# A change to a kernel

A Trainium2 kernel in Tile. Each change is traced through the code before it is run; then its result is given, and at the end why.

## The inputs

From the reference program:

~~~python
D_MODEL = 1024
BATCH = 1
SEQ = 512
DEPTH = 1
GRID_W = 64
CTX_LEN = 256
N_ADA = 6
HG_HEADS = 8
HG_DK = 128
HG_DV = 128
HG_CHUNK = 64
CONV_CH = 1024
CONV_K = 31
ATT_HEADS = 8
ATT_KV_HEADS = 4
ATT_GROUP = ATT_HEADS // ATT_KV_HEADS
HEAD_DIM = 128
ROPE_THETA = 10000.0
Q_BLOCK = 128
PEER_HEADS = 8
PEER_NKEYS = 128
PEER_EXPERTS = PEER_NKEYS * PEER_NKEYS
PEER_DQ = 256
PEER_TOPK = 16
PEER_BLOCK = 128
N_BRANCH = 3
EPS = 1e-6
ALPHA = (2 * DEPTH) ** 0.25
BETA = (8 * DEPTH) ** -0.25
IN_SPLITS = (
    ('hg_q', HG_HEADS * HG_DK),
    ('hg_f_fwd', HG_HEADS * HG_DK),
    ('hg_f_bwd', HG_HEADS * HG_DK),
    ('hg_i', HG_HEADS * HG_DV),
    ('hg_g', HG_HEADS * HG_DV),
    ('conv_glu', 2 * CONV_CH),
    ('att_q', ATT_HEADS * HEAD_DIM),
    ('att_k', ATT_KV_HEADS * HEAD_DIM),
    ('att_v', ATT_KV_HEADS * HEAD_DIM),
    ('merge_gate', N_BRANCH * D_MODEL),
)
IN_WIDTH = sum(w for _, w in IN_SPLITS)
_first_inputs = setup_inputs
~~~

The reference program's inputs, by name, type and shape:

~~~text
x: float32 [1, 512, 1024]
c: float32 [1, 1024]
ctx: float32 [1, 256, 1024]
c_ctx: float32 [1024]
w_ada: float32 [1, 1024, 6144]
b_ada: float32 [1, 6144]
w_in: float32 [1, 1024, 12288]
hg_lb_logits: float32 [1, 2, 1024]
hg_norm_g: float32 [1, 128]
w_hg_o: float32 [1, 1024, 1024]
conv_dw: float32 [1, 31, 1024]
conv_b: float32 [1, 1024]
conv_ln_g: float32 [1, 1024]
conv_ln_b: float32 [1, 1024]
w_conv_o: float32 [1, 1024, 1024]
att_qn_g: float32 [1, 128]
att_kn_g: float32 [1, 128]
w_att_o: float32 [1, 1024, 1024]
w_out: float32 [1, 1024, 1024]
ln1_g: float32 [1, 1024]
ln1_b: float32 [1, 1024]
peer_wq: float32 [1, 1024, 2048]
peer_k1: float32 [1, 128, 128]
peer_k2: float32 [1, 128, 128]
peer_u: float32 [1, 16384, 1024]
peer_v: float32 [1, 16384, 1024]
ln2_g: float32 [1, 1024]
ln2_b: float32 [1, 1024]
~~~

## The kernel

This version passes the check below. Parts that the changes do not touch are left out, as marked.

~~~python
from contextlib import ExitStack
import numpy as np
import concourse.bass as bass
import concourse.tile as tile
from concourse import mybir
from concourse.masks import make_identity
F32 = mybir.dt.float32
F32R = mybir.dt.float32r
I32 = mybir.dt.int32
U32 = mybir.dt.uint32
U8 = mybir.dt.uint8
BF16 = mybir.dt.bfloat16
F16 = mybir.dt.float16
GS = 2.0 ** 15
AF = mybir.ActivationFunctionType
ALU = mybir.AluOpType
AX = mybir.AxisListType
PSUM = bass.MemoryType.PSUM
T, TC, D, KT = 512, 256, 1024, 8
NB, NBC = T // 128, TC // 128
H = 8
NCAND = 50
TOPK = 16
EPS = 1e-6
ALPHA = 2 ** 0.25
TINY = float(np.finfo(np.float32).tiny)
LEVELS = (1, 2, 4, 8, 16, 32, 64)
Z_Q, Z_FF, Z_FB, Z_I, Z_G, Z_CA, Z_CG, Z_AQ, Z_AK, Z_AV, Z_MG = 0, 8, 16, 24, 32, 40, 48, 56, 64, 68, 72
# ... lines 29 to 31 left out
    def cols(w, n):
        w = w.reshape(KT, 128, w.shape[-1] // n, n)
        return np.ascontiguousarray(w.transpose(2, 1, 0, 3))
    def part(v):
        return np.ascontiguousarray(v.reshape(-1, 128).T)
# ... lines 37 to 78 left out
def body(tc, I, O):
    nc = tc.nc
    V, A, P, G = nc.vector, nc.scalar, nc.tensor, nc.gpsimd
    def dbg(name, src):
        if name in O:
            nc.sync.dma_start(O[name], src)
    def ap3(t, off, *dims):
        a = t[:]
        return bass.AP(tensor=a.tensor, offset=a.offset + off, ap=[list(a.ap[0])] + [list(d) for d in dims])
    def rowbc(src, n):
        return bass.AP(tensor=src.tensor, offset=src.offset, ap=[[0, 128], [1, n]])
    es = ExitStack()
    const = es.enter_context(tc.tile_pool(name="const", bufs=1))
    wes = ExitStack()
    wp = es.enter_context(tc.tile_pool(name="w", bufs=8))
    pms_ = ExitStack()
    pmm = pms_.enter_context(tc.tile_pool(name="pmm", bufs=3, space=PSUM))
    ident = const.tile([128, 128], F32, name="ident")
    make_identity(nc, ident)
    ones = const.tile([128, 1], F32, name="ones")
    V.memset(ones, 1.0)
    mhalf = const.tile([128, 8], F32, name="mhalf")
    V.memset(mhalf, -0.5)
    def wload(src, subs=(V, V), raw=None):
        raw = wp.tile([128, KT, 128], F32, name="wraw", bufs=3) if raw is None else raw
        nc.sync.dma_start(raw, src)
        his, los = [], []
        for i in range(2):
            r = raw[:, 4 * i:4 * i + 4, :]
            hi = wp.tile([128, 4, 128], F32R, name="whi")
            A.activation(hi, r, AF.Copy)
            lo = wp.tile([128, 4, 128], F32R, name="wlo")
            subs[i].tensor_sub(lo, r, hi.bitcast(F32))
            his.append(hi)
            los.append(lo)
        return his, los
    def split(hi, lo, src):
        A.activation(hi, src, AF.Copy)
        V.tensor_sub(lo, src, hi.bitcast(F32))
    def mm3(out, l, r, first, last):
        (lh, ll), (rh, rl) = l, r
        P.matmul(out, ll, rh, start=first, stop=False)
        P.matmul(out, lh, rl, start=False, stop=False)
        P.matmul(out, lh, rh, start=False, stop=last)
    def projT(out, w, x):
        for k in range(KT):
            mm3(out, [a[k // 4][:, k % 4, :] for a in w], [a[:, k, :] for a in x], k == 0, k == KT - 1)
    def pspow(out, ps, mul, tmp):
        V.tensor_scalar(tmp, ps, mul, EPS, op0=ALU.mult, op1=ALU.add)
        G.tensor_tensor(out, tmp, mhalf[:, :tmp.shape[-1]], op=ALU.pow)
    mod = const.tile([128, 48, 2], F32, name="mod")
    silc = const.tile([128, KT, 2], F32, name="silc")
    bada = const.tile([128, 48], F32, name="bada")
    cc = const.tile([128, KT, 2], F32, name="cc")
    nc.scalar.dma_start(cc, I['cc'])
    nc.scalar.dma_start(bada, I['b_ada'])
    A.activation(silc, cc, AF.Sigmoid)
    V.tensor_mul(silc, silc, cc)
    silp = const.tile([128, KT, 4], F32R, name="silp")
    V.tensor_copy(silp[:, :, 0:2], silc)
    V.tensor_sub(silp[:, :, 2:4], silc, silp[:, :, 0:2].bitcast(F32))
    comb = const.tile([128, 2], F32, name="comb")
    V.tensor_add(comb[:4, :], ident[:4, 0:2], ident[:4, 2:4])
    def ada_src(t, q_):
        return I['w_ada'][t, :, q_ * 2:q_ * 2 + 2, :].rearrange("p k (a e) -> p (k a) e", e=128)
    def ada(t, pool, row, rbufs, weights):
        ps = pmm.tile([128, 512], F32, name="mm")
        for q_ in range(4):
            his, los = weights(q_)
            for i in range(2):
                k = q_ * 2 + i
                hi, lo = [x[i].rearrange("p k e -> p (k e)") for x in (his, los)]
                P.matmul(ps[:4, :], silp[:, k, :], hi, start=k == 0, stop=False)
                P.matmul(ps[:2, :], silp[:, k, 0:2], lo, start=False, stop=k == KT - 1)
            if q_ < 3:
                yield
        row = pool.tile([128, 512], F32, name=row, bufs=rbufs)
        V.tensor_copy(row[:4, :], ps[:4, :])
        yield
        pt = pmm.tile([128, 4, 2], F32, name="mm")
        for i in range(4):
            P.matmul(pt[:, i, :], row[:4, i * 128:(i + 1) * 128], comb[:4, :], start=True, stop=True)
        V.tensor_tensor(mod[:, 4 * t:4 * t + 4, :], pt, bada[:, 4 * t:4 * t + 4, None].to_broadcast([128, 4, 2]), op=ALU.add)
        yield
    es1 = ExitStack()
    es2 = ExitStack()
    xp = es2.enter_context(tc.tile_pool(name="xp", bufs=1))
    xhl = [xp.tile([128, KT, T], F32R, name=n) for n in ("xh", "xl")]
    cxs = ExitStack()
    cx = cxs.enter_context(tc.tile_pool(name="cx", bufs=1))
    chl = [cx.tile([128, KT, TC], F32R, name=n) for n in ("ch", "cl")]
    css = ExitStack()
    cst = css.enter_context(tc.tile_pool(name="cst", bufs=1))
    masks = cst.tile([128, 7, 128], U8, name="masks")
    hgn = cst.tile([128, 1], F32, name="hgn")
    nc.scalar.dma_start(hgn, I['hg_g'])
    dw = cst.tile([128, KT, 31], F32, name="dw")
    nc.scalar.dma_start(dw, I['dw'])
    chan = {}
    for n in ('cb', 'clg', 'clb'):
        chan[n] = cst.tile([128, KT], F32, name=n)
        nc.scalar.dma_start(chan[n], I[n])
    hcs = ExitStack()
    hc = hcs.enter_context(tc.tile_pool(name="hc", bufs=1))
    og = hc.tile([128, H, T], F32, name="og")
    u = hc.tile([128, KT, T], F32, name="u")
    hs = ExitStack()
    hp = hs.enter_context(tc.tile_pool(name="hp", bufs=2))
    psc = hs.enter_context(tc.tile_pool(name="psc", bufs=2, space=PSUM))
    pms = hs.enter_context(tc.tile_pool(name="pms", bufs=3, space=PSUM))
    for half in range(2):
        ks = range(4 * half, 4 * half + 4)
        for t in (half, 2 + half):
            for _ in ada(t, hp, "sg", 2, lambda q_: wload(ada_src(t, q_), (V, V), hp.tile([128, KT, 128], F32, name=("F", "KS", "QP")[q_ % 3]))):
                pass
        V.tensor_scalar(mod[:, 8 + ks[0]:12 + ks[0], :], mod[:, 8 + ks[0]:12 + ks[0], :], 1.0, None, op0=ALU.add)
        for src, hl, j, n in (('xT', xhl, 0, T), ('cT', chl, 1, TC)):
            for k in ks:
                raw = hp.tile([128, T], F32, name="sg")
                nc.scalar.dma_start(raw[:, :n], I[src][:, k, :])
                xm = hp.tile([128, T], F32, name="KM")
                V.tensor_scalar(xm[:, :n], raw[:, :n], mod[:, 8 + k, j:j + 1], mod[:, k, j:j + 1], op0=ALU.mult, op1=ALU.add)
                split(hl[0][:, k, :], hl[1][:, k, :], xm[:, :n])
    mf = hp.tile([128, 7, 128], F32, name="F")
    nc.scalar.dma_start(mf, I['masks'])
    V.tensor_copy(masks, mf)
    lbl = cst.tile([128, 2, H], F32, name="lbl")
    nc.scalar.dma_start(lbl, I['lbl'])
    lbe = cst.tile([128, 2, H], F32, name="lbe")
    V.tensor_sub(lbe, lbl, lbl)
    A.activation(lbe, lbe, AF.Exp)
    lbp = cst.tile([128, 2, H], F32, name="lbp")
    V.reciprocal(lbp, lbe)
    V.tensor_mul(lbp, lbp, lbe)
    lb = cst.tile([128, 2, H], F32, name="lb")
    V.tensor_sub(lb, lbp, lbp)
    omlb = cst.tile([128, 2, H], F32, name="omlb")
    V.tensor_scalar(omlb, lb, -1.0, 1.0, op0=ALU.mult, op1=ALU.add)
    def gates(ps, h, d, f, k, n):
        s = hp.tile([128, T], F32, name="sg")
        A.activation(s[:, :n], ps, AF.Sigmoid)
        V.tensor_scalar(f, s[:, :n], omlb[:, d, h:h + 1], lb[:, d, h:h + 1], op0=ALU.mult, op1=ALU.add)
        V.tensor_scalar(f, f, TINY, None, op0=ALU.max)
        s = hp.tile([128, T], F32, name="sg")
        A.activation(s[:, :n], ps, AF.Sigmoid, scale=-1.0)
        V.tensor_scalar(k, s[:, :n], omlb[:, d, h:h + 1], None, op0=ALU.mult)
    def head(h, Vx, Vc):
        wq, wf, wb, wg = [wload(I['w_in'][z + h]) for z in (Z_Q, Z_FF, Z_FB, Z_G)]
        F = hp.tile([128, 2, T], F32, name="F")
        KS = hp.tile([128, 2, T], F32, name="KS")
        QP = hp.tile([128, 2, T], F32, name="QP")
        KT_ = hp.tile([128, 6, 128], F32, name="KTt")
        S = hp.tile([128, 2, NB, 128], F32, name="S")
        for d, w in ((0, wf), (1, wb)):
            ps = pmm.tile([128, T], F32, name="mm")
            projT(ps[:, :TC], w, chl)
            fc = hp.tile([128, TC], F32, name="fc")
            kc = hp.tile([128, TC], F32, name="kc")
            gates(ps[:, :TC], h, d, fc, kc, TC)
            sc = hp.tile([128, TC + 1], F32, name="scan")
            if d == 0:
                V.memset(sc[:, TC:TC + 1], 1.0)
                V.tensor_tensor_scan(ap3(sc, TC - 1, [-1, TC]), ap3(fc, TC - 1, [-1, TC]), ap3(fc, TC - 1, [-1, TC]),
                                     initial=1.0, op0=ALU.mult, op1=ALU.bypass)
                V.tensor_mul(kc, kc, sc[:, 1:])
            else:
                V.memset(sc[:, 0:1], 1.0)
                V.tensor_tensor_scan(sc[:, 1:], fc, fc, initial=1.0, op0=ALU.mult, op1=ALU.bypass)
                V.tensor_mul(kc, kc, sc[:, :TC])
            pt = pms.tile([128, NBC, 128], F32, name="ms")
            for b in range(NBC):
                P.transpose(pt[:, b, :], kc[:, b * 128:(b + 1) * 128], ident)
            kt = hp.tile([128, NBC, 128], F32, name="kct")
            A.activation(kt, pt, AF.Copy)
            ps = pms.tile([128, 128], F32, name="ms")
            for b in range(NBC):
                P.matmul(ps, kt[:, b, :], Vc[:, b, :], start=b == 0, stop=b == NBC - 1)
            V.tensor_copy(S[:, d, 0 if d == 0 else NB - 1, :], ps)
        for d, w in ((0, wf), (1, wb)):
            ps = pmm.tile([128, T], F32, name="mm")
            projT(ps, w, xhl)
            gates(ps, h, d, F[:, d, :], KS[:, d, :], T)
        ps = pmm.tile([128, T], F32, name="mm")
        projT(ps, wq, xhl)
        s = hp.tile([128, T], F32, name="sg")
        A.activation(s, ps, AF.Sigmoid)
        q = hp.tile([128, T], F32, name="q", bufs=1)
        V.tensor_mul(q, ps, s)
        for d in range(2):
            V.tensor_mul(QP[:, d, :], q, F[:, d, :])
        scT = hp.tile([128, NB, 128], F32, name="scT")
        KM = hp.tile([128, T], F32, name="KM")
        V.tensor_add(KM, KS[:, 0, :], KS[:, 1, :])
        ps = psc.tile([128, NB, 128], F32, name="sc")
# ... lines 273 to 276 left out
        for li, w_ in enumerate(LEVELS):
            n = T // w_
            KM = hp.tile([128, T], F32, name="KM")
            km4 = KM[:].rearrange("p (b x i) -> p b x i", x=2, i=w_)
            A.activation(km4, ap3(KS, 0, [2 * w_, n // 2], [T + w_, 2], [1, w_]), AF.Copy)
            ps = psc.tile([128, NB, 128], F32, name="sc")
# ... lines 283 to 290 left out
            nt = hp.tile([128, 2, n // 2], F32, name=f"tot{w_}", bufs=1)
            V.tensor_tensor(nt, ap3(tot, 0, [n, 2], [2, n // 2]), ap3(tot, 1, [n, 2], [2, n // 2]), op=ALU.mult)
            tot = nt
        for d in range(2):
            pt = pms.tile([128, 3, 128], F32, name="ms")
# ... lines 296 to 299 left out
        for d in range(2):
            for j in range(3):
                b = j if d == 0 else 3 - j
                nb = b + 1 if d == 0 else b - 1
                ps = pms.tile([128, 128], F32, name="ms")
                P.matmul(ps, KT_[:, 3 * d + b - d, :], Vx[:, b, :], start=True, stop=True)
                V.scalar_tensor_tensor(S[:, d, nb, :], S[:, d, b, :], tot[:, d, b:b + 1], ps, op0=ALU.mult, op1=ALU.add)
        oT = pms.tile([128, NB, 128], F32, name="ms")
# ... lines 308 to 312 left out
    def head_out(h, oT, wg):
        sq = hp.tile([128, T], F32, name="sg")
        A.activation(sq, oT, AF.Square)
        st = pms.tile([128, NB], F32, name="ms")
        for b in range(NB):
            P.matmul(st[:, b:b + 1], sq[:, b * 128:(b + 1) * 128], ones, start=True, stop=True)
        t1 = hp.tile([128, NB], F32, name="st1")
        rs = hp.tile([128, NB], F32, name="st2")
        pspow(rs, st, 1.0 / 128, t1)
        ps = pmm.tile([128, T], F32, name="mm")
        projT(ps, wg, xhl)
        s = hp.tile([128, T], F32, name="sg")
        A.activation(s, ps, AF.Sigmoid)
        V.scalar_tensor_tensor(s, ps, hgn, s, op0=ALU.mult, op1=ALU.mult)
        V.tensor_mul(s, oT, s)
        bc = pms.tile([128, NB, 128], F32, name="ms")
# ... lines 329 to 331 left out
    def conv(j):
        wg, wa = [wload(I['w_in'][z + j]) for z in (Z_CG, Z_CA)]
        ps = pmm.tile([128, T], F32, name="mm")
        projT(ps, wg, xhl)
        s = hp.tile([128, T], F32, name="sg")
        A.activation(s, ps, AF.Sigmoid)
        up = hp.tile([128, T + 30], F32, name="up")
        V.memset(up[:, :15], 0.0)
        V.memset(up[:, T + 15:], 0.0)
        ps = pmm.tile([128, T], F32, name="mm")
        projT(ps, wa, xhl)
        V.tensor_mul(up[:, 15:15 + T], ps, s)
        acc = u[:, j, :]
# ... lines 345 to 347 left out
    for h in range(H):
        w = wload(I['w_in'][Z_I + h])
        Vt = []
        for x, n in ((xhl, NB), (chl, NBC)):
            ps = pmm.tile([128, T], F32, name="mm")
            projT(ps[:, :n * 128], w, x)
            iT = hp.tile([128, T], F32, name="sg")
            A.activation(iT[:, :n * 128], ps[:, :n * 128], AF.Copy)
            pt = pms.tile([128, n, 128], F32, name="ms")
            for b in range(n):
                P.transpose(pt[:, b, :], iT[:, b * 128:(b + 1) * 128], ident)
            v = hp.tile([128, n, 128], F32, name=f"V{n}")
            A.activation(v, pt, AF.Copy)
            Vt.append(v)
        st = head(h, *Vt)
        conv(h)
        head_out(h, *st)
    hs.close()
    dbg('og', og)
    dbg('u', u)
    mx = ExitStack()
    mixp = mx.enter_context(tc.tile_pool(name="mixp", bufs=1, side="right"))
    mix = mixp.tile([128, KT, T], F32, name="mix")
    def merge(i, ohl, wname, pool, tmp="ms"):
        for j in range(KT):
            w = wload(I['w_in'][Z_MG + 8 * i + j])
            ps = pmm.tile([128, T], F32, name="mm")
            projT(ps, w, xhl)
            s = pool.tile([128, T], F32, name=tmp, bufs=2)
            A.activation(s, ps, AF.Sigmoid)
            w = wload(I[wname][j])
            ps = pmm.tile([128, T], F32, name="mm")
            projT(ps, w, ohl)
            if i == 0:
                V.tensor_mul(mix[:, j, :], ps, s)
            else:
                V.tensor_mul(s, ps, s)
                G.tensor_add(mix[:, j, :], mix[:, j, :], s)
    ms = ExitStack()
    mp = ms.enter_context(tc.tile_pool(name="mp", bufs=1))
    pst = ms.enter_context(tc.tile_pool(name="pst", bufs=2, space=PSUM))
    ohl = [mp.tile([128, KT, T], F32R, name=n) for n in ("ohi", "olo")]
    for j in range(KT):
        split(ohl[0][:, j, :], ohl[1][:, j, :], og[:, j, :])
    merge(0, ohl, 'w_hg_o', mp)
    def chan_mean(src, scale):
        st = pst.tile([128, NB], F32, name="st")
        for b in range(NB):
            for j in range(KT):
                P.matmul(st[:, b:b + 1], src[:, j, b * 128:(b + 1) * 128], ones, start=j == 0, stop=j == KT - 1)
        return st
    def bcast(cols):
        bc = pst.tile([128, NB, 128], F32, name="bc")
        for b in range(NB):
            P.matmul(bc[:, b, :], cols[:, b:b + 1].to_broadcast([128, 128]), ident, start=True, stop=True)
        return bc
    st = chan_mean(u, None)
    mu = mp.tile([128, NB], F32, name="mu")
    V.tensor_scalar(mu, st, 1.0 / D, None, op0=ALU.mult)
    bc = bcast(mu)
    sq = mp.tile([128, KT, T], F32, name="sq")
# ... lines 409 to 412 left out
    t1 = mp.tile([128, NB], F32, name="lt")
    rs = mp.tile([128, NB], F32, name="lrs")
    pspow(rs, st, 1.0 / D, t1)
    bc = bcast(rs)
    ohl = [mp.tile([128, KT, T], F32R, name=n) for n in ("ohi", "olo")]
    for j in range(KT):
# ... lines 419 to 421 left out
        s = mp.tile([128, T], F32, name="ms", bufs=2)
        A.activation(s, uj, AF.Sigmoid)
        V.tensor_mul(uj, uj, s)
        split(ohl[0][:, j, :], ohl[1][:, j, :], uj)
    merge(1, ohl, 'w_conv_o', mp)
    ms.close()
    hcs.close()
    css.close()
    pms_.close()
    oats = ExitStack()
    oat = oats.enter_context(tc.tile_pool(name="oat", bufs=1)).tile([128, H, T], F32, name="oat")
    ats = ExitStack()
    pmm = ats.enter_context(tc.tile_pool(name="pmm", bufs=2, space=PSUM))
    ap_ = ats.enter_context(tc.tile_pool(name="ap", bufs=2))
    pss = ats.enter_context(tc.tile_pool(name="pss", bufs=2, space=PSUM))
    ppt = ats.enter_context(tc.tile_pool(name="ppt", bufs=2, space=PSUM))
    cosT = ap_.tile([128, T], F32, name="cosT", bufs=1)
    sinT = ap_.tile([128, T], F32, name="sinT", bufs=1)
    swap = ap_.tile([128, 128], F32, name="swap", bufs=1)
    qng = ap_.tile([128, 2], F32, name="qng", bufs=1)
    for t_, n in ((cosT, 'cosT'), (sinT, 'sinT'), (swap, 'swap')):
        nc.scalar.dma_start(t_, I[n])
    nc.scalar.dma_start(qng[:, 0:1], I['att_qn_g'].rearrange("o d -> d o"))
    nc.scalar.dma_start(qng[:, 1:2], I['att_kn_g'].rearrange("o d -> d o"))
    identr = ap_.tile([128, 128], F32R, name="identr", bufs=1)
    V.tensor_copy(identr, ident)
    SC = 128 ** -0.5
    def square(ps, n):
        sq = ap_.tile([128, T], F32, name="asq", bufs=3)
        A.activation(sq[:, :n * 128], ps[:, :n * 128], AF.Square)
        return sq
    def stat(sq, n):
        st = pmm.tile([128, NB], F32, name="mm")
        for b in range(n):
            P.matmul(st[:, b:b + 1], sq[:, b * 128:(b + 1) * 128], ones, start=True, stop=True)
        t1 = ap_.tile([128, NB], F32, name="at", bufs=2)
        rs = ap_.tile([128, NB], F32, name="ars", bufs=5)
        pspow(rs[:, :n], st[:, :n], 1.0 / 128, t1[:, :n])
        return rs
    def rope(out, zg):
        rot = pmm.tile([128, T], F32, name="mm")
        P.matmul(rot, swap, zg, start=True, stop=True)
        r = ap_.tile([128, T], F32, name="asq", bufs=3)
        V.tensor_mul(r, rot, sinT)
        V.tensor_mul(out, zg, cosT)
        V.tensor_add(out, out, r)
    def bcast1(cols, n):
        bc = pmm.tile([128, NB, 128], F32, name="mm")
        for b in range(n):
            P.matmul(bc[:, b, :], cols[:, b:b + 1].to_broadcast([128, 128]), ident, start=True, stop=True)
        return bc[:].rearrange("p b t -> p (b t)")
    NS = NB + NBC
    ET = mybir.EngineType
    manual = {ET.PE, ET.DVE, ET.Activation, ET.Pool}
    order = ExitStack()
    order.enter_context(tc.manual_schedule(engines=manual))
    todo, ready = [], []
    ADA = {0: [4], 1: [5], 2: [6], 3: [7, 8, 9, 10, 11]}
    def want(z, *more):
        todo.extend([(I['w_in'][z], (G, G)) if isinstance(z, int) else (ada_src(z[0], q_), (G, G)) for z in (z,) + more
                     for q_ in range(1 if isinstance(z, int) else 4)])
    want(Z_AK, Z_AQ, Z_AV, Z_AQ + 1)
    for g in range(3):
        want((ADA[g][0],), Z_AK + g + 1, Z_AQ + 2 * g + 2, Z_AV + g + 1, Z_AQ + 2 * g + 3)
    want(*[(t,) for t in ADA[3]])
    def fetch_next(n=3):
        if todo and len(ready) < n:
            ready.append(wload(*todo.pop(0)))
    def feed():
        fetch_next(1)
        return ready.pop(0)
    kTs, Vas = {}, {}
    qT = [ap_.tile([128, T], F32R, name=n, bufs=1) for n in ("qh", "ql")]
    PT = [ap_.tile([128, NS, T], F32R, name=n, bufs=1) for n in ("PTh", "PTl")]
    SEG = ((xhl, NB, 0), (chl, NBC, NB))
    def key(g):
        kT = kTs[g] = [ap_.tile([128, T + TC], F32R, name=n) for n in ("kh", "kl")]
        w = feed()
        zs = []
        for x, n, o_ in SEG:
            ps = pmm.tile([128, T], F32, name="mm")
            for k in range(KT):
                mm3(ps[:, :n * 128], [a[k // 4][:, k % 4, :] for a in w], [a[:, k, :] for a in x], k == 0, k == KT - 1)
                if k == 3 and n == NB:
                    yield
            zg = ap_.tile([128, T], F32, name="zg", bufs=3)
            A.activation(zg[:, :n * 128], ps[:, :n * 128], AF.Copy, scale=qng[:, 1:2])
            zs.append((zg, square(ps, n)))
            yield
        rss = [stat(sq, n) for (x, n, o_), (zg, sq) in zip(SEG, zs)]
        yield
        for (x, n, o_), (zg, sq), rs in zip(SEG, zs, rss):
            k_ = ap_.tile([128, T], F32, name="qT", bufs=2)[:, :n * 128]
            if n == NB:
                rope(k_, zg)
                V.tensor_mul(k_, k_, bcast1(rs, n))
            else:
                V.tensor_mul(k_, zg[:, :n * 128], bcast1(rs, n)[:, :n * 128])
            sl = slice(o_ * 128, (o_ + n) * 128)
            split(kT[0][:, sl], kT[1][:, sl], k_)
            yield
    def value(g):
        Va = Vas[g] = [ap_.tile([128, NS, 128], F32R, name=n) for n in ("vh", "vl")]
        w = feed()
        vs = []
        for x, n, o_ in SEG:
            ps = pmm.tile([128, T], F32, name="mm")
            for k in range(KT):
                mm3(ps[:, :n * 128], [a[k // 4][:, k % 4, :] for a in w], [a[:, k, :] for a in x], k == 0, k == KT - 1)
                if k == 3 and n == NB:
                    yield
            vT = ap_.tile([128, T], F32, name="zg", bufs=3)
            A.activation(vT[:, :n * 128], ps[:, :n * 128], AF.Copy)
            vs.append(vT)
            yield
        for (x, n, o_), vT in zip(SEG, vs):
            pt = pmm.tile([128, NB, 128], F32, name="mm")
            for b in range(n):
                P.transpose(pt[:, b, :], vT[:, b * 128:(b + 1) * 128], ident)
            split(Va[0][:, o_:o_ + n, :], Va[1][:, o_:o_ + n, :], pt[:, :n, :])
            yield
    qs = {}
    def query(h):
        w = feed()
        ps = pmm.tile([128, T], F32, name="mm")
        for k in range(KT):
            mm3(ps, [a[k // 4][:, k % 4, :] for a in w], [a[:, k, :] for a in xhl], k == 0, k == KT - 1)
            if k % 2 and k < KT - 1:
                yield
        zg = ap_.tile([128, T], F32, name="zg", bufs=3)
        A.activation(zg, ps, AF.Copy, scale=qng[:, 0:1])
        sq = square(ps, NB)
        yield
        rs = stat(sq, NB)
        V.tensor_scalar(rs, rs, SC, None, op0=ALU.mult)
        yield
        qt = ap_.tile([128, T], F32, name="qT", bufs=2)
        rope(qt, zg)
        qs[h] = rs, qt
        yield
    def begin(h):
        split(qT[0], qT[1], qs[h][1])
    pb, sb = {}, {}
    def scores(h, b):
        S = sb[b] = pss.tile([128, T + TC], F32, name="S")
        for sl in (slice(0, T), slice(T, T + TC)):
            mm3(S[:, sl], [t_[:, b * 128:(b + 1) * 128] for t_ in qT], [t_[:, sl] for t_ in kTs[h // 2]], True, True)
    def softmax(h, b):
        rs = qs[h][0]
        S = sb.pop(b)
        m = ap_.tile([128, 1], F32, name="smax")
        V.tensor_reduce(m, S, axis=AX.X, op=ALU.max)
        V.tensor_scalar(m, m, rs[:, b:b + 1], -1.0, op0=ALU.mult, op1=ALU.mult)
        p_ = ap_.tile([128, T + TC], F32, name="P")
        sm = ap_.tile([128, 1], F32, name="ssum")
        A.activation(p_, S, AF.Exp, scale=rs[:, b:b + 1], bias=m, accum_out=sm)
        pb[b] = p_, sm
    def norm(h, b):
        p_, sm = pb[b]
        V.reciprocal(sm, sm)
        V.tensor_scalar(p_, p_, sm, None, op0=ALU.mult)
    def turn(b):
        p_ = pb.pop(b)[0]
        for q_ in range(2):
            pt = ppt.tile([128, 3, 128], F32, name="pt")
            for j in range(3):
                c = q_ * 3 + j
                P.transpose(pt[:, j, :], p_[:, c * 128:(c + 1) * 128], ident)
            o_ = [t_[:, q_ * 3:q_ * 3 + 3, b * 128:(b + 1) * 128] for t_ in PT]
            split(o_[0], o_[1], pt)
    def out(h):
        ps = pmm.tile([128, T], F32, name="mm")
        for s_ in range(NS):
            mm3(ps, [t_[:, s_, :] for t_ in Vas[h // 2]], [t_[:, s_, :] for t_ in PT], s_ == 0, s_ == NS - 1)
        A.activation(oat[:, h, :], ps, AF.Copy)
    def run(*gens):
        for g in gens:
            for _ in g:
                pass
    def go(*gens):
        for g in gens:
            next(g, None)
    def slot(n, early=(), late=(), end=(), pre=()):
        h, b = divmod(n, NB)
        if n + 1 < NB * H:
            softmax(*divmod(n + 1, NB))
        go(*pre)
        if n + 2 < NB * H:
            scores(*divmod(n + 2, NB))
        fetch_next()
        norm(h, b)
        if b == 0 and h:
            out(h - 1)
        go(*early)
        fetch_next()
        turn(b)
        go(*late)
        fetch_next()
        go(*end)
    def do(f, *x):
        f(*x)
        yield
    def adas(g):
        for t in ADA[g]:
            yield from ada(t, ap_, "asq", 3, lambda q_: feed())
    for _ in range(3):
        fetch_next()
    k_, qa, v_, qb = key(0), query(0), value(0), query(1)
    go(k_, k_, k_)
    fetch_next()
    go(qa, k_, qa, k_, qa, k_, qa)
    fetch_next()
    go(v_, qa, v_, qa)
    begin(0)
    go(v_)
    fetch_next()
    scores(0, 0)
    go(v_, qb, v_)
    softmax(0, 0)
    scores(0, 1)
    go(qb)
    for g in range(4):
        n = 8 * g
        a_ = adas(g)
        slot(n, (), (qb, qb))
        slot(n + 1, (qb, a_), (qb, a_), (do(begin, 2 * g + 1),))
        if g == 3:
            for i in range(2, 8):
                if i == 6:
                    order.close()
                slot(n + i, (a_,), (a_, a_), (), (a_,))
            run(a_)
            break
        k_, qa, v_ = key(g + 1), query(2 * g + 2), value(g + 1)
        slot(n + 2, (k_, a_), (k_,), (), (a_, a_))
        slot(n + 3, (k_,), (qa, qa))
        slot(n + 4, (), (qa, k_, qa))
        slot(n + 5, (qa, k_), (k_, qa, v_), (do(begin, 2 * g + 2),))
        qb = query(2 * g + 3)
        slot(n + 6, (v_,), (qb,), (), (v_,))
        slot(n + 7, (qb, v_), (v_,))
    out(H - 1)
    V.tensor_scalar(mod[:, 32:40, :], mod[:, 32:40, :], 1.0, None, op0=ALU.add)
    ats.close()
    pmm = wes.enter_context(tc.tile_pool(name="pmm", bufs=3, space=PSUM))
    m2s = ExitStack()
    m2 = m2s.enter_context(tc.tile_pool(name="m2", bufs=1))
    ohl = [m2.tile([128, KT, T], F32R, name=n) for n in ("ohi", "olo")]
    for j in range(KT):
        split(ohl[0][:, j, :], ohl[1][:, j, :], oat[:, j, :])
    merge(2, ohl, 'w_att_o', m2)
    m2s.close()
    oats.close()
    cxs.close()
    es2.close()
    dbg('mix', mix)
    ths = ExitStack()
    thp = ths.enter_context(tc.tile_pool(name="thp", bufs=1))
    thl = [thp.tile([128, KT, T], F32R, name=n) for n in ("th", "tl")]
    ops = ExitStack()
    op = ops.enter_context(tc.tile_pool(name="op", bufs=2))
    x1 = op.tile([128, NB, D], F32, name="x1", bufs=1)
    ptr = ops.enter_context(tc.tile_pool(name="ptr", bufs=3, space=PSUM))
    ohl = [op.tile([128, KT, T], F32R, name=n, bufs=1) for n in ("ohi", "olo")]
    for j in range(KT):
        split(ohl[0][:, j, :], ohl[1][:, j, :], mix[:, j, :])
    mx.close()
    x1p = es1.enter_context(tc.tile_pool(name="x1p", bufs=1, side="right"))
    thd = [x1p.tile([128, KT, T - 128], F32R, name=n) for n in ("thd", "tld")]
    ttok = x1p.tile([128, D], F32, name="ttok")
    x1d = tc.dram_tile([NB, 128, D], F32, name="x1d")
    lnr = [op.tile([128, D], F32, name=n, bufs=1) for n in ("l1g", "l1b")]
    nc.scalar.dma_start(lnr[0], rowbc(I['ln1_g'], D))
    nc.scalar.dma_start(lnr[1], rowbc(I['ln1_b'], D))
    for j in range(KT):
        w = wload(I['w_out'][j])
        ps = pmm.tile([128, T], F32, name="mm")
        projT(ps, w, ohl)
        xr = op.tile([128, T], F32, name="xr")
        nc.scalar.dma_start(xr, I['xT'][:, j, :])
        A.activation(xr, xr, AF.Copy, scale=ALPHA)
        y = op.tile([128, T], F32, name="y")
        V.scalar_tensor_tensor(y, ps, mod[:, 16 + j, 0:1], xr, op0=ALU.mult, op1=ALU.add)
        pt = ptr.tile([128, NB, 128], F32, name="pt")
        for b in range(NB):
            P.transpose(pt[:, b, :], y[:, b * 128:(b + 1) * 128], ident)
        A.activation(x1[:, :, j * 128:(j + 1) * 128], pt, AF.Copy)
    def layer_norm(xb, g_, b_, pool):
        st = pool.tile([128, 2, 6], F32, name="bst")
        for i in range(2):
            V.bn_stats(st[:, i, :], xb[:, i * 512:(i + 1) * 512])
        mv = pool.tile([128, 2], F32, name="bmv")
        V.bn_aggr(mv, st)
        rs = pool.tile([128, 1], F32, name="brs")
        pspow(rs, mv[:, 1:2], 1.0, mv[:, 1:2])
        V.tensor_scalar(xb, xb, mv[:, 0:1], rs, op0=ALU.subtract, op1=ALU.mult)
        V.tensor_mul(xb, xb, g_)
        V.tensor_add(xb, xb, b_)
    for b in range(NB):
        xb = x1[:, b, :]
        layer_norm(xb, lnr[0], lnr[1], op)
        nc.scalar.dma_start(x1d[b], xb)
        for q_ in range(2):
            pt = ptr.tile([128, NB, 128], F32, name="pt")
            for i in range(4):
                j = q_ * 4 + i
                P.transpose(pt[:, i, :], xb[:, j * 128:(j + 1) * 128], ident)
            tf = op.tile([128, 4, 128], F32, name="tf")
            for i in range(4):
                j = q_ * 4 + i
                V.tensor_scalar(tf[:, i, :], pt[:, i, :], mod[:, 32 + j, 0:1], mod[:, 24 + j, 0:1], op0=ALU.mult, op1=ALU.add)
            sl = (slice(None), slice(q_ * 4, q_ * 4 + 4), slice(b * 128, b * 128 + 128))
            split(thl[0][sl], thl[1][sl], tf)
            if b == 0:
                pt = ptr.tile([128, NB, 128], F32, name="pt")
                for i in range(4):
                    P.transpose(pt[:, i, :], tf[:, i, :], ident)
                A.activation(ttok[:, q_ * 512:(q_ + 1) * 512], pt, AF.Copy)
    dbg('x1', x1)
    dbg('ttok', ttok)
    ops.close()
    NS_ = H * TOPK
    TD = T - 128
    HI = 32
    GT = 8
    NA = 28
    NEG = -3.0e38
    order = ExitStack()
    order.enter_context(tc.manual_schedule(engines=manual))
    gap = es1.enter_context(tc.tile_pool(name="gap", bufs=1, side="right"))
    tks = ExitStack()
    tk = tks.enter_context(tc.tile_pool(name="tk", bufs=2))
    psk = tks.enter_context(tc.tile_pool(name="psk", bufs=4, space=PSUM))
    io8 = gap.tile([128, 128, GT], F16, name="io8")
    arun = gap.tile([128, HI, TD], F32, name="gt")
    exf = tk.tile([128, NB, H, TOPK], F32, name="exf", bufs=1)
    gat = tk.tile([128, NB, H, TOPK], F32, name="gat", bufs=1)
    keys = tk.tile([128, 2, 128], F32, name="keys", bufs=1)
    nc.sync.dma_start(keys, I['k12T'])
    iraw = tk.tile([128, 128], F32, name="iraw", bufs=1)
    nc.sync.dma_start(iraw, I['iota'])
    iotaf = tk.tile([128, NCAND, TOPK], F32, name="eq", bufs=4)
    nc.sync.dma_start(iotaf, I['iotac'].rearrange("p (c k) -> p c k", k=TOPK))
    iotac = tk.tile([128, NCAND, TOPK], BF16, name="iotac", bufs=1)
    vrows = I['v'].rearrange("(a b) d -> a b d", b=128)
    UV = {}
    def fetch(item):
        kind, i = item
        src = {'q': I['wq'], 'u': I['uT'], 'v': None}[kind]
        src = vrows[:, i, :] if kind == 'v' else src[i]
        if kind != 'q':
            src = src.rearrange("p (k e) -> p k e", e=128)
        UV[item] = wload(src, SUBS[kind])
    def activations(pool, name, i2, dst):
        ps = pool.tile([128, TD], F32, name=name)
        projT(ps, UV.pop(('u', i2)), thd)
        A.activation(dst, ps, AF.Gelu_apprx_tanh)
    AHEAD = [1, 3, 5]
    items = []
    for h in range(H):
        items += [('q', 2 * h), ('q', 2 * h + 1)]
        if h in AHEAD:
            items += [('u', AHEAD.index(h))]
    items += [('u', i) for i in range(len(AHEAD), NA)]
    SUBS = {'q': (G, G), 'u': (G, G)}
    pos = [0, 0]
    def ahead(n):
        while pos[0] < min(pos[1] + n, len(items)):
            fetch(items[pos[0]])
            pos[0] += 1
    late = []
    def next_item(pool, name):
        if pos[1] == len(items):
            return
        ahead(3)
# ... lines 797 to 800 left out
        else:
            ps = pool.tile([128, T], F32, name=name)
            projT(ps, UV.pop((kind, i)), thl)
            qT = tk.tile([128, T], F32, name="pq")
            A.activation(qT, ps, AF.Copy)
        while late:
            late.pop()()
        if kind == 'q':
            def scores():
                sc = psk.tile([128, NB, 128], F32, name="sk")
                for b in range(NB):
                    P.matmul(sc[:, b, :], qT[:, b * 128:(b + 1) * 128], keys[:, i % 2, :], start=True, stop=True)
                score[i] = sc
            late.append(scores)
    score = {}
    ahead(2)
# ... lines 817 to 821 left out
    def equal(h, b, cf, pay):
        eb = tk.tile([128, NCAND, TOPK], BF16, name="eb", bufs=4)
        V.tensor_tensor(eb, iotac, cf[:, b:b + 1, :].to_broadcast([128, NCAND, TOPK]), op=ALU.is_equal)
        return h, b, eb, pay
    def pick(h, b, eb, pay):
        eq = tk.tile([128, NCAND, TOPK], F32, name="eq", bufs=4)
        G.tensor_tensor(eq, eb, pay[:, b, :, None].to_broadcast([128, NCAND, TOPK]), op=ALU.mult)
        return h, b, eq
    def total(h, b, eq):
        if b % 2:
            V.tensor_reduce(exf[:, b, h, :], eq[:].rearrange("p c k -> p k c"), axis=AX.X, op=ALU.add)
        else:
            for k in range(TOPK):
                ej = tk.tile([128, NCAND], F32, name="ej")
                A.activation(ej, eq[:, :, k], AF.Copy, accum_out=exf[:, b, h, k:k + 1])
    stage = [[], [], []]
    def decodes():
        new, stage[0] = stage[0][:2], stage[0][2:]
        for x in stage[2]:
            total(*x)
        stage[2] = [pick(*x) for x in stage[1]]
        stage[1] = [equal(*x) for x in new]
    def best(a_, i_, src, wk):
        R = range(NB)
        for b in R:
            V.max(a_[:, b, :8], src[:, b, :])
        for b in R:
            V.max_index(i_[:, b, :8], a_[:, b, :8], src[:, b, :])
        for b in R:
            V.match_replace(out=wk[:, b, :], in_to_replace=a_[:, b, :8], in_values=src[:, b, :], imm_value=NEG)
        for b in R:
            V.max(a_[:, b, 8:], wk[:, b, :])
        for b in R:
            V.max_index(i_[:, b, 8:], a_[:, b, 8:], wk[:, b, :])
    def best_keys(h, s_, vv, ix):
        wk = tk.tile([128, NB, 128], F32, name="wk", bufs=1)
        best(vv[:, s_], ix[:, s_], score.pop(2 * h + s_), wk)
    next_item(pmm, "mm")
    for h in range(H):
        vv = tk.tile([128, 2, NB, TOPK], F32, name="vv")
        ii = tk.tile([128, 2, NB, TOPK], F32, name="ii")
        ix = tk.tile([128, 2, NB, TOPK], U32, name="ix")
        next_item(pmm, "mm")
        best_keys(h, 0, vv, ix)
        decodes()
        for _ in range(2 if h in AHEAD else 1):
            next_item(pmm, "mm")
        best_keys(h, 1, vv, ix)
        decodes()
        V.tensor_copy(ii, ix)
        V.tensor_scalar(ii[:, 0], ii[:, 0], 128.0, None, op0=ALU.mult)
        cand = tk.tile([128, NB, NCAND], F32, name="cand")
        pay = tk.tile([128, NB, NCAND], F32, name="pay")
# ... lines 875 to 883 left out
        ci = tk.tile([128, NB, TOPK], U32, name="ci")
        best(top, ci, cand, cand)
        cf = tk.tile([128, NB, TOPK], BF16, name="cf")
        V.tensor_copy(cf, ci)
        stage[0] += [(h, b, cf, pay) for b in range(NB)]
    TR = [3, 2, 2, 2]
    for n in TR[:2]:
        for _ in range(n):
            next_item(pmm, "mm")
        decodes()
    sm = tk.tile([128, NB, H], F32, name="gsum", bufs=1)
# ... lines 895 to 897 left out
    V.tensor_reduce(sm, gat, axis=AX.X, op=ALU.add)
    V.reciprocal(sm, sm)
    V.tensor_tensor(gat, gat, sm[:, :, :, None].to_broadcast([128, NB, H, TOPK]), op=ALU.mult)
    for n in TR[2:]:
        for _ in range(n):
            next_item(pmm, "mm")
        decodes()
    dbg('exf', exf)
    dbg('gat', gat)
    idx0 = x1p.tile([128, NS_], I32, name="idx0")
    g0 = x1p.tile([128, NS_], F32, name="g0")
    islot = x1p.tile([128, 2, TD], F16, name="islot")
    gslot = x1p.tile([128, 2, TD], F16, name="gslot")
    ei = tk.tile([128, NB - 1, NS_], I32, name="ei", bufs=1)
    V.tensor_copy(ei, exf[:, 1:].rearrange("p b h k -> p b (h k)"))
    e2 = tk.tile([128, 2, NB - 1, NS_], I32, name="e2", bufs=1)
    V.tensor_scalar(e2[:, 0], ei, 7, None, op0=ALU.logical_shift_right)
    V.tensor_scalar(e2[:, 1], ei, 127, None, op0=ALU.bitwise_and)
    ef = tk.tile([128, 2, NB - 1, NS_], F32, name="ef", bufs=1)
    V.tensor_copy(ef, e2)
    for b in range(1, NB):
        pt = psk.tile([128, 3, 128], F32, name="sk")
# ... lines 920 to 924 left out
        gr = tk.tile([128, 128], F32, name="gr")
# ... lines 926 to 929 left out
    V.tensor_copy(g0, gat[:, 0].rearrange("p h k -> p (h k)"))
    tks.close()
    ths.close()
    pes = ExitStack()
    pp = pes.enter_context(tc.tile_pool(name="pp", bufs=2))
    pgs = ExitStack()
    pg = pgs.enter_context(tc.tile_pool(name="pg", bufs=2, space=PSUM))
    ysb = pp.tile([128, D], F32, name="ysb", bufs=1)
    act = pp.tile([128, NS_], F32, name="act", bufs=1)
    class Gates:
        def __init__(self, c, gt, t0, pool):
            self.c, self.gt, self.t0, self.pool, self.ops = c, gt, t0, pool, []
        def onehots(self, u_):
            t1, c = self.t0 + u_ * GT, self.c
            o1 = pp.tile([128, 128, GT], F16, name="o1")
            V.tensor_tensor(o1, io8, islot[:, 0:1, t1:t1 + GT].to_broadcast([128, 128, GT]), op=ALU.is_equal)
            o2 = pp.tile([128, HI, GT], F16, name="o2", bufs=1)
            V.tensor_tensor(o2, io8[:, c * HI:(c + 1) * HI, :], islot[:, 1:2, t1:t1 + GT].to_broadcast([128, HI, GT]),
                            op=ALU.is_equal)
            o3 = pp.tile([128, 2, HI, GT], F16, name="o3")
            V.tensor_tensor(o3, o2[:, None].to_broadcast([128, 2, HI, GT]),
                            gslot[:, :, None, t1:t1 + GT].to_broadcast([128, 2, HI, GT]), op=ALU.mult)
            self.ops.append((o1, o3))
        def products(self, u_):
            if u_ == 0:
                self.ps = self.pool.tile([128, 2 * GT, HI], F32, name="pa")
            o1, o3 = self.ops[u_]
            for i in range(GT):
                for j in range(2):
                    P.matmul(self.ps[:, u_ * GT + i, :], o1[:, :, i], o3[:, j, :, i], start=j == 0, stop=j == 1)
        def copy(self):
            o = self.gt[:, :, self.t0:self.t0 + 2 * GT].rearrange("p i t -> p t i")
            A.activation(o, self.ps, AF.Copy, scale=1.0 / GS)
    steps = TD // (2 * GT)
    def gate_steps(c, pool):
        gt = gap.tile([128, HI, TD], F32, name="gt") if c % 2 else pp.tile([128, HI, TD], F32, name="gt", bufs=1)
        return gt, [Gates(c, gt, 2 * GT * i, pool) for i in range(steps)]
    gt0, build = gate_steps(0, pg)
    def parts():
        while pos[1] < len(items):
# ... lines 970 to 972 left out
            ps = pmm.tile([128, T], F32, name="mm")
            w = UV.pop(('u', i2))
            for k in range(KT):
                mm3(ps[:, :TD], [a[k // 4][:, k % 4, :] for a in w], [a[:, k, :] for a in thd], k == 0, k == KT - 1)
                if k % 2 and k < KT - 1:
                    yield
            A.activation(arun[:, i2, :], ps[:, :TD], AF.Gelu_apprx_tanh)
            yield
    run = parts()
    for x in build:
        for u_ in range(2):
            x.onehots(u_)
            next(run, None)
            x.products(u_)
        x.copy()
    SUBS.update(u=(V, V), v=(V, G))
    ph = {}
    def halves(i2, a_):
        ph[i2] = [pp.tile([128, TD], F32R, name=n) for n in ("ph", "pl")]
        split(ph[i2][0], ph[i2][1], a_)
    def gate(i0, i1):
        V.tensor_mul(gt0[:, i0:i1, :], gt0[:, i0:i1, :], arun[:, i0:i1, :])
# ... lines 995 to 998 left out
    fetch(('v', 1))
    for _ in run:
        pass
    pgs.close()
    wes.close()
    pacc = pes.enter_context(tc.tile_pool(name="pacc", bufs=1, space=PSUM))
    pa = pes.enter_context(tc.tile_pool(name="pa", bufs=2, space=PSUM))
    acc = [pacc.tile([128, 512], F32, name=f"acc{i}") for i in range(2 * (NB - 1))]
    rows = {}
    def row(n):
        if n < 2 * NS_:
            r = pp.tile([128, D], F32, name="raw", bufs=3)
            G.indirect_dma_start(out=r, out_offset=None, in_=I['u'] if n < NS_ else I['v'],
                                 in_offset=bass.IndirectOffsetOnAxis(ap=idx0[:, n % NS_:n % NS_ + 1], axis=0))
            rows[n] = r
# ... lines 1014 to 1016 left out
    def gather_step():
# ... lines 1018 to 1026 left out
        elif s_ == 0:
            V.tensor_scalar(ysb, r, act[:, 0:1], None, op0=ALU.mult)
        else:
            V.scalar_tensor_tensor(ysb, r, act[:, s_:s_ + 1], ysb, op0=ALU.mult, op1=ALU.add)
        row(n + 3 - 1)
        gathered[0] += 1
    NT = 128
    chunk = {0: gt0}
    gates = {}
    budget = [2.7 if i < NA else 4.9 for i in range(NT)]
    GC = 25
    rho = (3 * GC + NS_ * 2.4) / sum(budget) * 1.03
    spent = [0.0, 0.0]
    begun, copies = [], []
    def products():
        while begun:
            x = begun.pop(0)
            x.products(0)
            x.products(1)
            copies.append(x)
    def flush():
        while copies:
            copies.pop(0).copy()
    def gate_step():
        products()
        x = build.pop(0)
        x.onehots(0)
        x.onehots(1)
        begun.append(x)
    for i in range(NT):
        c = i // HI
        if i % HI == 0 and c + 1 < NT // HI:
            chunk[c + 1], build = gate_steps(c + 1, pa)
            built = 0
        spent[0] += budget[i]
        todo = []
        if c + 1 < NT // HI:
            S0 = 0 if c else (NA + 3) // 4
            cb = budget[c * HI:(c + 1) * HI]
            want = min(1.0, sum(cb[S0:i % HI + 1]) / sum(cb[S0:HI - 2])) * steps
# ... lines 1067 to 1075 left out
        def some(n):
            for f in todo[:n]:
                f()
            del todo[:n]
        n = i + 1
        if NA <= n < NT:
            if n + 1 < NT:
                fetch(('u', n + 1))
            a_ = pp.tile([128, TD], F32, name="a")
            ps = pa.tile([128, TD], F32, name="pa")
# ... lines 1086 to 1113 left out
    fin = pp.tile([128, HI, TD], F32, name="gt", bufs=1)[:].rearrange("p i t -> p (i t)")
# ... lines 1115 to 1118 left out
    for q_ in range(2):
        ps = pa.tile([128, 4, 128], F32, name="pa")
# ... lines 1121 to 1123 left out
    for b in range(NB):
        xb, y = fin[3 + b], fin[7 + b]
        nc.sync.dma_start(xb, x1d[b])
        st = pp.tile([128, 2, 6], F32, name="bst")
# ... lines 1128 to 1132 left out
        mv = pp.tile([128, 2], F32, name="bmv")
        V.bn_aggr(mv, st)
        rs = pp.tile([128, 1], F32, name="brs")
# ... lines 1136 to 1146 left out
def kernel(**inputs):
# ... lines 1148 to 1150 left out
    arrays, I = {}, {}
    for name, a in host_layout(inputs).items():
        arrays[f"in_{name}_dram"] = a
        I[name] = nc.dram_tensor(f"in_{name}_dram", a.shape, mybir.dt.from_np(a.dtype), kind="ExternalInput").ap()
    out = nc.dram_tensor("out_0_dram", (NB, 128, D), F32, kind="ExternalOutput").ap()
# ... lines 1156 to 1160 left out
~~~

## The check

Each version is built for the chip and then run in the instruction-level simulator with its race detector on. The run must end, and the outputs must be finite and agree with the reference within bounds. A version can fail by a data race, a semaphore race, a deadlock, NaN or inf, wrong values, a read of memory that it has not written, or a refusal by the build. The simulator fills memory that was never written with NaN and refuses most reads of bytes that still belong to an earlier tile. Tile gives a tile its slot at its first write; tiles of one tag take their slots in the order in which the code first writes them, while other ready work may be reordered; a deadlock over slots is found when the kernel is built.

## Change 1, to the kernel above

~~~diff
--- before.py
+++ after.py
@@ -476,14 +476,17 @@
     order = ExitStack()
     order.enter_context(tc.manual_schedule(engines=manual))
     todo, ready = [], []
-    ADA = {0: [4], 1: [5], 2: [6], 3: [7, 8, 9, 10, 11]}
+    ADA = {0: [4, 6], 1: [5, 7], 2: [8], 3: [9]}
     def want(z, *more):
-        todo.extend([(I['w_in'][z], (G, G)) if isinstance(z, int) else (ada_src(z[0], q_), (G, G)) for z in (z,) + more
-                     for q_ in range(1 if isinstance(z, int) else 4)])
+        todo.extend([(I['w_in'][z], (G, G)) if isinstance(z, int) else (ada_src(z[0], q_), (G, G)) if isinstance(z, tuple) else (z, (V, G))
+                     for z in (z,) + more for q_ in range(4 if isinstance(z, tuple) else 1)])
     want(Z_AK, Z_AQ, Z_AV, Z_AQ + 1)
     for g in range(3):
         want((ADA[g][0],), Z_AK + g + 1, Z_AQ + 2 * g + 2, Z_AV + g + 1, Z_AQ + 2 * g + 3)
+        if g < 2:
+            want((ADA[g][1],))
     want(*[(t,) for t in ADA[3]])
+    want(*[Z_MG + 16 + j for j in range(KT)])
     def fetch_next(n=3):
         if todo and len(ready) < n:
             ready.append(wload(*todo.pop(0)))
@@ -618,6 +621,9 @@
         go(*late)
         fetch_next()
         go(*end)
+    def chain(gens):
+        for g in gens:
+            yield from g
     def do(f, *x):
         f(*x)
         yield
@@ -640,17 +646,35 @@
     softmax(0, 0)
     scores(0, 1)
     go(qb)
+    sg = []
+    def mgate(j):
+        w = feed()
+        ps = pmm.tile([128, T], F32, name="mm")
+        for k in range(KT):
+            mm3(ps, [a[k // 4][:, k % 4, :] for a in w], [a[:, k, :] for a in xhl], k == 0, k == KT - 1)
+            if k % 2 and k < KT - 1:
+                yield
+        s = ap_.tile([128, T], F32, name=("zg", "qT", "asq")[j % 3 if j < 6 else (0, 2)[j - 6]], bufs=(3, 2, 3)[j % 3 if j < 6 else (0, 2)[j - 6]])
+        A.activation(s, ps, AF.Sigmoid)
+        sg.append(s)
+        yield
+    ohl = ([None] * KT, [None] * KT)
     for g in range(4):
         n = 8 * g
         a_ = adas(g)
         slot(n, (), (qb, qb))
         slot(n + 1, (qb, a_), (qb, a_), (do(begin, 2 * g + 1),))
         if g == 3:
+            m_ = chain([mgate(j) for j in range(KT)])
+            for h in range(2):
+                for i, nm in ((0, "kh"), (1, "kl")) if h == 0 else ((0, "vh"), (1, "vl")):
+                    t_ = ap_.tile([128, T + TC] if h == 0 else [128, NS, 128], F32R, name=nm)
+                    ohl[i][h] = t_[:, :T] if h == 0 else t_[:, :NB, :].rearrange("p n e -> p (n e)")
             for i in range(2, 8):
-                if i == 6:
-                    order.close()
-                slot(n + i, (a_,), (a_, a_), (), (a_,))
-            run(a_)
+                slot(n + i, (m_, m_), (m_, m_), (), (a_, m_) if i < 7 else (m_,))
+            for h in range(2):
+                split(ohl[0][h], ohl[1][h], oat[:, h, :])
+            run(a_, m_)
             break
         k_, qa, v_ = key(g + 1), query(2 * g + 2), value(g + 1)
         slot(n + 2, (k_, a_), (k_,), (), (a_, a_))
@@ -658,20 +682,31 @@
         slot(n + 4, (), (qa, k_, qa))
         slot(n + 5, (qa, k_), (k_, qa, v_), (do(begin, 2 * g + 2),))
         qb = query(2 * g + 3)
-        slot(n + 6, (v_,), (qb,), (), (v_,))
-        slot(n + 7, (qb, v_), (v_,))
+        slot(n + 6, (v_, a_), (qb, a_), (), (v_,))
+        slot(n + 7, (qb, v_, a_), (v_, a_), (), (a_,))
+    want(*[I['w_att_o'][j] for j in range(KT)])
     out(H - 1)
+    fetch_next()
+    fetch_next()
     V.tensor_scalar(mod[:, 32:40, :], mod[:, 32:40, :], 1.0, None, op0=ALU.add)
+    PT = [ap_.tile([128, NS, T], F32R, name=n, bufs=1) for n in ("PTh", "PTl")]
+    for h in range(2, H):
+        for i in range(2):
+            ohl[i][h] = PT[i][:, h - 2, :]
+        split(ohl[0][h], ohl[1][h], oat[:, h, :])
+    for j in range(KT):
+        w = feed()
+        ps = pmm.tile([128, T], F32, name="mm")
+        for k in range(KT):
+            mm3(ps, [a[k // 4][:, k % 4, :] for a in w], [a[k] for a in ohl], k == 0, k == KT - 1)
+            if k % 3 == 1:
+                fetch_next()
+        V.tensor_mul(sg[j], ps, sg[j])
+        G.tensor_add(mix[:, j, :], mix[:, j, :], sg[j])
+    order.close()
     ats.close()
+    oats.close()
     pmm = wes.enter_context(tc.tile_pool(name="pmm", bufs=3, space=PSUM))
-    m2s = ExitStack()
-    m2 = m2s.enter_context(tc.tile_pool(name="m2", bufs=1))
-    ohl = [m2.tile([128, KT, T], F32R, name=n) for n in ("ohi", "olo")]
-    for j in range(KT):
-        split(ohl[0][:, j, :], ohl[1][:, j, :], oat[:, j, :])
-    merge(2, ohl, 'w_att_o', m2)
-    m2s.close()
-    oats.close()
     cxs.close()
     es2.close()
     dbg('mix', mix)
@@ -693,6 +728,7 @@
     lnr = [op.tile([128, D], F32, name=n, bufs=1) for n in ("l1g", "l1b")]
     nc.scalar.dma_start(lnr[0], rowbc(I['ln1_g'], D))
     nc.scalar.dma_start(lnr[1], rowbc(I['ln1_b'], D))
+    late = [ada(t, op, "xr", 2, lambda q_, t=t: wload(ada_src(t, q_))) for t in (10, 11)]
     for j in range(KT):
         w = wload(I['w_out'][j])
         ps = pmm.tile([128, T], F32, name="mm")
@@ -719,6 +755,8 @@
         V.tensor_add(xb, xb, b_)
     for b in range(NB):
         xb = x1[:, b, :]
+        for _ in range(3 - b % 2):
+            next(late[b // 2])
         layer_norm(xb, lnr[0], lnr[1], op)
         nc.scalar.dma_start(x1d[b], xb)
         for q_ in range(2):
~~~

### Trace

1. The diff, hunk by hunk.
 - `ADA` becomes `{0: [4, 6], 1: [5, 7], 2: [8], 3: [9]}`. `want` queues second ada rows, then `Z_MG + 16 + j`, in `todo` (tags `wraw`, `whi`, `wlo`).
 - `chain` is a new generator helper.
 - `mgate` uses PSUM tag `mm` and SBUF tags `zg`, `qT`, `asq`. Group 3 takes `kh`, `kl`, `vh`, `vl` tiles for `ohl[.][0..1]`, and `order.close()` moves later.
 - Slots n+6 and n+7 gain `a_` steps (PSUM tag `mm`).
 - The tail queues `w_att_o`, takes new `PTh`/`PTl` tiles, and does the third merge inside the manual schedule.
 - The old `m2` merge is removed, and `oats.close()` moves up.
 - Ada rows 10 and 11 run in the output stage with tag `xr`, stepped in the layer-norm loop.

2. Weight operands. `want` now accepts an int, a tuple or an access pattern; `isinstance(z, tuple)` gives 4 entries and anything else 1. Both kinds of weight load as `[128, KT, 128]`, so `ada`'s `rearrange("p k e -> p (k e)")` is legal on either. No shape refusal arises from handing one weight to the other's consumer.

3. Step counts of `ada`. Its yields are q0, q1, q2 (`if q_ < 3: yield`), then q3 with `V.tensor_copy(row[:4, :], ps[:4, :])`, then `pt` with `mod`: five. `ps = pmm.tile(...)` is first written by q0's matmul and last read by the row copy in step 4. With `[4, 6]`, `yield from` makes the sixth `next` start ada 6 at q0. In group 0, slot 1 gives `a_` two steps, and slot 2 gives two in `pre` and one in `early`: five, so ada 4 is complete. Slot 6's `early` step is therefore the sixth.

4. Does the order of `feed()` match `todo`? For g = 0 the queue after AV+1 holds AQ+3, then the four quarters of ada 6. Slot 6 is `slot(n + 6, (v_, a_), (qb, a_), (), (v_,))`: `pre` v_, `early` v_, a_, `late` qb, a_. The early `a_` calls `feed()` before `qb` has been started, so `ready.pop(0)` gives ada 6 q0 the weights of AQ+3, and `qb` then takes ada 6's q0 weights. These are finite numbers of the right shape, hence a wrong `mod` block and a wrong query head if execution gets that far.

5. Weight slots at that point. `ready` holds at most 3 pairs of halves and one generator holds another weight: 4 × 2 = 8 tiles in `bufs=8`. `v_` finishes with its weight in its third step, just before `a_` feeds, and ada's weight is consumed within the step. The 8 slots suffice here.

6. PSUM slots. The `pmm` in force is `tile_pool(name="pmm", bufs=2, space=PSUM)`, so tag `mm` has two slots. The steps of the other generators need counting.
 - `value`: step 1 is half of segment 0, step 2 the rest and its copy, step 3 segment 1 and its copy, and steps 4 and 5 each take a new `pt = pmm.tile([128, NB, 128], F32, name="mm")`. `v_` gets step 1 in slot 5 late, 2 in slot 6 pre, 3 in slot 6 early, 4 in slot 7 early, 5 in slot 7 late.
 - `query`: step 1 writes `ps` and yields after k = 1, step 2 after k = 3, step 3 after k = 5, and step 4 finishes and reads `ps` for `zg` and `square`. `qb` gets step 1 in slot 6 late, 2 in slot 7 early, and 3 and 4 only in slot 0 late of the next group.

7. Running slots 6 and 7 of g = 0 over the two `mm` slots.
 - Slot 6 pre: v_ step 2 ends segment 0, and its slot is freed by the `vT` copy.
 - Slot 6 early: v_ step 3 writes and frees a slot; a_ q0 then writes its `ps`, call it slot X, held until the row copy.
 - Slot 6 late: qb step 1 writes its `ps` into the other slot, Y; a_ q1 adds into X. Both slots are held.
 - Slot 7 is `slot(n + 7, (qb, v_, a_), (v_, a_), (), (a_,))`. Pre: a_ q2 into X. Since b = 3, `out` is not called. Early: qb step 2 into Y, then v_ step 4, `P.transpose(pt[:, b, :], ...)`, the first write of a third `mm` tile; only after that a_ q3.

8. Can either slot be released before those transposes? X needs `V.tensor_copy(row[:4, :], ps[:4, :])`, which waits for q3's matmuls with `stop=k == KT - 1`; these follow the transposes on TensorE. Y needs qb's `A.activation(zg, ps, ...)`, which waits for k = 7, issued in slot 0 of group 1, later still.

9. Could the scheduler move q3 ahead of the transposes? `tc.manual_schedule(engines=manual)` lists `ET.PE`, and in this version `order.close()` comes after the third merge, so TensorE keeps code order throughout. The Trainium skill's TensorE page also says matmuls start and complete in program order, with only LDWEIGHTS pulled ahead. The transpose waits for a slot that only later TensorE work can free: a cycle. In the earlier version neither slot 6 nor slot 7 had an `a_`, so X was free and `pt` took it.

10. Could another pool supply `pt`? The pools are `pss` 2 × 3072 bytes (two banks each, 4 banks), `ppt` 2 banks and `pmm` 2 banks: the 8 banks of the PSUM page. Tags do not share across pools, so there is no third `mm` slot.

11. The remaining places, briefly. In group 3, slot n+2 `pre` is `(a_, m_)`: a_ takes ada 9 q2, then `mgate(0)` calls `feed()` and gets ada 9 q3, a second mismatch of the kind in step 4. The `mm` count there stays at two: a_'s `ps` is freed at q3 in slot n+3 before `out` in slot n+4. The retained `sg` tiles are zg 3 (j = 0, 3, 6), qT 2 (1, 4) and asq 3 (2, 5, 7), equal to the bufs; ada 9's `asq` row comes in slot n+3, before all three are held. Rows 10 and 11 receive 3 + 2 = 5 steps each, before `mod[:, 40:48]` can be used. The lines of `host_layout` and `next_item` that are left out do not bear on this.

12. Weighing. Two faults stand: weights handed to the wrong consumers (finite wrong values), and a third `mm` tile wanted in group 0, slot 7 while two are held by work that comes later on TensorE. The second does not depend on timing and is met when slots are assigned at build, before any value is compared. The forecast is a deadlock over PSUM slots, with wrong values behind it.

Verdict before the run: it deadlocks (chance of passing: 2 in 100).

### Result

The version deadlocked.

~~~text
DeadlockException: Deadlock detected!
Tile mm_7604 (needed by I-7605, InstMatmult from kernel.py::543) is waiting for a slot of tag 'mm' (without tag= or offset=, a tile's tag is its name) of pool 'pmm' (bufs=2); all of that tag's slots are held by mm_7521, mm_7548.
Tile wraw_7786 (needed by I-7787, InstDMACopy from kernel.py::104) is waiting for a slot of tag 'wraw' (without tag= or offset=, a tile's tag is its name) of pool 'w' (bufs=3); all of that tag's slots are held by wraw_7617, wraw_7650, wraw_7753.
If the tiles on a line above must be live at the same time, raise bufs= for their tag or give some of them another tag.
  line 1194, in kernel: with tile.TileContext(nc) as tc:
~~~

## Trying a fix

Steps 7 to 9 found this: mm_7604 is the `pt` of `value`; mm_7521 and mm_7548 hold ada 6's and `qb`'s sums. wraw_7786 waits behind that. Ada must give up its sum before `qb` starts. The weight mismatches of steps 4 and 11 need matching orders too.

~~~diff
--- before.py
+++ after.py
@@ -483,7 +483,5 @@
     want(Z_AK, Z_AQ, Z_AV, Z_AQ + 1)
     for g in range(3):
-        want((ADA[g][0],), Z_AK + g + 1, Z_AQ + 2 * g + 2, Z_AV + g + 1, Z_AQ + 2 * g + 3)
-        if g < 2:
-            want((ADA[g][1],))
+        want((ADA[g][0],), Z_AK + g + 1, Z_AQ + 2 * g + 2, Z_AV + g + 1, *[(t,) for t in ADA[g][1:]], Z_AQ + 2 * g + 3)
     want(*[(t,) for t in ADA[3]])
     want(*[Z_MG + 16 + j for j in range(KT)])
@@ -672,5 +670,5 @@
                     ohl[i][h] = t_[:, :T] if h == 0 else t_[:, :NB, :].rearrange("p n e -> p (n e)")
             for i in range(2, 8):
-                slot(n + i, (m_, m_), (m_, m_), (), (a_, m_) if i < 7 else (m_,))
+                slot(n + i, (m_, m_), (m_, m_), (), (a_, a_, m_) if i < 7 else (m_,))
             for h in range(2):
                 split(ohl[0][h], ohl[1][h], oat[:, h, :])
@@ -683,6 +681,6 @@
         slot(n + 5, (qa, k_), (k_, qa, v_), (do(begin, 2 * g + 2),))
         qb = query(2 * g + 3)
-        slot(n + 6, (v_, a_), (qb, a_), (), (v_,))
-        slot(n + 7, (qb, v_, a_), (v_, a_), (), (a_,))
+        slot(n + 6, (v_, a_, a_), (a_, a_, qb), (), (v_,))
+        slot(n + 7, (qb, v_), (v_,), (), (a_,))
     want(*[I['w_att_o'][j] for j in range(KT)])
     out(H - 1)
~~~

Ada's four quarters now run between the last projection of `v_` and the first of `qb`, so `mm` peaks at two, and `todo` lists them there. In group 3 both remaining quarters precede `mgate(0)`. Live weights stay at four pairs of halves, and `asq` holds only the row around slot n+6. The tail's reused `kh`, `vh` and `PTh` tiles were never reached before; recounted, they fit, but a fault hidden there is the main risk. Chance of passing: 85 in 100.

The patched version passed the check.

The run confirms that the build finishes and the values agree; the patched version was not run on a chip. The patch cures the fault and keeps the change, but only the fifth step of ada 6 and 7 is left in slot n+7; their four quarters all run in slot n+6. "Ada must give up its sum before `qb` starts" is too strong: its row copy need only precede the fourth step of `v_`. Neither weight-order mend was tested alone.

## Why change 1 failed

All slots of a tag held, with every release waiting for matmuls that stand behind the waiting write in TensorE's code order, is a deadlock: the message gives the first half, `manual_schedule` with `ET.PE` the second. Before the change the same transposes stood beside `qb` with no ada accumulator open. The weight order has its own rule: `ready.pop(0)` serves whichever generator asks first, so `todo` must list the weights in the order of the `feed()` calls.

On a chip. The build stops while the instructions are being ordered, so no program exists and nothing reaches a chip.

The trace in hindsight. The forecast was right. Steps 7 to 9 decided it, and their counts hold, as do ada's five steps and 4 + 2 + 2 = 8 banks. The result settles that no third slot turns up. The wrong weight order of steps 4 and 11 was masked, not run; the patched version mends it in both places together with the slots, so no run shows it alone. No deciding step rested on left-out lines.

To carry over. When another generator that keeps a tile live across yields is interleaved under a manual schedule, count the tiles of that tag live at each step against `bufs`. Where all slots are held, check that at least one release does not depend on work that the kept order puts behind the next tile's first write. Where the generators share one queue of weights, check the order of their feeds as well.
